# A change to a kernel

A Trainium2 kernel in raw Bass. Each change is traced through the code before it is run; then its result is given, and at the end why.

## The inputs

From the reference program:

~~~python
D_MODEL = 1024
BATCH = 1
SEQ = 256
DEPTH = 2
CTX_LEN = 256
GRID_W = 64
HEAD_DIM = 64
N_Q_HEADS = 4
N_KV_HEADS = 2
Q_PER_KV = N_Q_HEADS // N_KV_HEADS
Q_W = N_Q_HEADS * HEAD_DIM
KV_W = N_KV_HEADS * HEAD_DIM
FOURIER_GROUPS = 4
FOURIER_GROUP_W = 64
F_W = FOURIER_GROUPS * FOURIER_GROUP_W
N_BRANCH = 4
BRANCH_W = 256
IN_W = 3 * (Q_W + 2 * KV_W) + F_W + N_BRANCH * D_MODEL
Q_BLOCK = 128
WINDOW = 128
NA_KH_MAX = 8
NA_KW = 16
ROPE_THETA = 10000.0
N_EXPERTS = 16
EXPERT_FF = 1024
EC_CAPACITY = 2
N_MOD = 6
DN_ALPHA = (2 * DEPTH) ** 0.25
DN_BETA = (8 * DEPTH) ** -0.25
LN_EPS = 1e-6
RMS_EPS = 1e-6
NEG_INF = -1e30
DEEPNORM_ALPHA = (2 * DEPTH) ** 0.25
DEEPNORM_BETA = (8 * DEPTH) ** -0.25
LN_EPS_2 = 1e-5
CONV_CH = D_MODEL
CONV_WIDTH = 31
SSM_INNER = D_MODEL
SSM_HEAD_DIM = 64
SSM_HEADS = SSM_INNER // SSM_HEAD_DIM
SSM_GROUPS = 2
SSM_HPG = SSM_HEADS // SSM_GROUPS
SSM_STATE = 128
SSM_CONV = 4
SSM_CHUNK = 128
EVEN_MIX = CONV_CH + SSM_INNER
GLA_HEADS = 4
def setup_inputs(seed=0):
    out = dict(first_inputs(seed))
    for name, value in second_inputs(seed + 1).items():
        if name != "x":
            out[name + "_2"] = value
    return out
def setup_inputs(seed=0):
    import zlib
    import numpy as np
    out = dict(_drawn_inputs(seed))
    spreads = {}
    factors = {'ctx': 8.0,
     'c_ctx': 3.891,
     'b_mod': 8.0,
     'qk_gain': 8.0,
     'sink_logit': 64.0,
     'na_rpb': 8.0,
     'even_conv_b_2': 8.0,
     'even_conv_ln_g_2': 8.0,
     'even_conv_ln_b_2': 8.0,
     'even_ssm_conv_b_2': 8.0,
     'even_d_skip_2': 8.0,
     'even_ssm_norm_g_2': 8.0,
     'odd_b_gate_2': 5.736,
     'odd_head_norm_g_2': 25.251}
    for name, (base, spread) in spreads.items():
        noise = np.random.default_rng([zlib.crc32(name.encode()), seed]).standard_normal(out[name].shape)
        drawn = base * np.exp(spread * noise) if base else spread * noise
        out[name] = __import__('jax').numpy.asarray(drawn.astype(out[name].dtype))
    for name, factor in factors.items():
        out[name] = (out[name] * factor).astype(out[name].dtype)
    return out
~~~

## The kernel

This version passes the check below. Parts that the changes do not touch are left out, as marked.

~~~python
from contextlib import ExitStack
import numpy as np
import concourse.bass as bass
from concourse import mybir
F32 = mybir.dt.float32
U32 = mybir.dt.uint32
ALU = mybir.AluOpType
ACT = mybir.ActivationFunctionType
AX = mybir.AxisListType
P = 128
D = 1024
KT = D // P
S = 256
TB = S // P
UNIT = 2048
UC = UNIT // KT
RING = 8
DEPTH = 2
HD = 64
E = 16
CAP = 32
# ... lines 22 to 24 left out
CONV_W, SSM_W = 31, 4
SSM_HEADS = 16
GLA_CHUNK, GLA_TAU = 64, 16.0
MOD_UNITS = 6 * D // UC
EXPERT_UNITS = 12
GROUP = 4
GROUP_UNITS = GROUP * EXPERT_UNITS
def columns(widths):
    at, out = 0, {}
# ... lines 34 to 51 left out
        at, width = CON[name]
# ... lines 53 to 89 left out
def units_of(w):
    k, n = w.shape
    return w.reshape(k // D, KT, P, n // UC, UC).transpose(3, 0, 2, 1, 4).reshape(-1, P, UNIT)
def weight_stream(i):
    parts = [units_of(i["w_mod"][l]) for l in range(DEPTH)]
    for l in range(DEPTH):
        w_in = units_of(i["w_in"][l])
        parts.append(w_in[:7])
        for b in range(4):
            parts.append(w_in[7 + 4 * b:11 + 4 * b])
# ... lines 100 to 108 stand in the diff
        parts += [even[c:c + 1], even[4 + c:5 + c]]
    parts += [even[12:], even[8:12], units_of(i["even_w_out_2"][0])]
    for l in range(DEPTH):
# ... lines 112 to 120 left out
        at, width = VEC[name]
# ... lines 122 to 149 left out
class Count:
    def __init__(self, engine):
        self.engine, self.n, self.turn, self.per = engine, {}, None, {}
    def at(self, sem, more=1, less=0):
        self.skip(sem, more)
        value = self.n[sem.name] - less
        assert value > 0, sem.name
        per = self.per.get(sem.name, 0)
        return value if self.turn is None or not per else self.turn * per + value
    def skip(self, sem, more):
        self.n[sem.name] = self.n.get(sem.name, 0) + more
    def loop(self, times, per):
        return _Loop(self, times, per)
class _Loop:
    def __init__(self, count, times, per):
        self.count, self.times, self.per = count, times, {s.name: k for s, k in per}
# ... lines 166 to 169 left out
        c.turn, c.per = self.fori.__enter__(), self.per
# ... lines 171 to 178 left out
        c.turn, c.per = None, {}
        return done
def build(nc, ap, out):
    units = ap["units"]
    n_units = units.shape[0]
    with ExitStack() as ctx:
        def sb(name, *shape):
            return ctx.enter_context(nc.sbuf_tensor(name, [P, *shape], F32))
        def sem(name):
            return ctx.enter_context(nc.semaphore(name))
        ring = sb("ring", RING, UNIT)
        vec = sb("vec", NVEC)
        con = sb("con", NCON)
# ... lines 192 to 198 stand in the diff
        def uflat(x):
            return x[:, :, :].rearrange("p k n -> p (k n)")
        def V(name):
            at, width = VEC[name]
            return vec[:, at:at + width]
        def C(name, rows=P):
            at, width = CON[name]
            return con[0:rows, at:at + width]
        def part(at, *shape, of=arena, rows=P):
            n = int(np.prod(shape))
            v = of[0:rows, at:at + n]
            if len(shape) == 2:
                v = v.rearrange("p (a b) -> p a b", b=shape[1])
            if len(shape) == 3:
                v = v.rearrange("p (a b c) -> p a b c", b=shape[1], c=shape[2])
            if len(shape) == 4:
# ... lines 215 to 220 stand in the diff
        prob = [part(8704, 4, 512), part(10752, 4, 512)]
        probT = part(12800, 4, 512)
# ... lines 223 to 228 left out
        gate = part(4096, KT, 512)
        gated = [part(12800, 2, 512), part(13824, 2, 512)]
        sq1 = part(8704, KT, 512)
        xs = part(0, KT, E, 64)
        wsel = part(8192, 4, 512)
        acc = part(10240, KT, 512)
        y4 = part(14336, 2, D)
# ... lines 236 to 242 stand in the diff
        aff = part(19776, TB, 2, E)
        rowa, rowb, rowc = part(19840, S), part(20096, S), part(20352, S)
        rank = part(20608, TB, 2, E)
        top8 = part(20672, 4, 8)
        onesrow = part(20704, S)
        sq2 = part(0, KT, 512)
        cpad = part(0, KT, CONV_W - 1 + S)
# ... lines 250 to 257 stand in the diff
        cb = part(18708, 2, 384)
        decay = [part(19476, 384), part(19860, 384)]
        mask = [part(20244, 384), part(20628, 384)]
        sel = part(0, SSM_HEADS, P, rows=16)
        dtv, acs = small[0:16, 768:1024], small[0:16, 256:512]
        dts, dtc = small[0:16, 512:768], small[0:16, 0:256]
# ... lines 264 to 282 left out
        low = part(19456, S, rows=16)
        gmid = part(19712, 4, S)
        gend = part(20736, 4, 4)
        stat = small[:, 0:512]
        stat2 = small[:, 512:1024]
        tick = small[:, 1160:1161]
        es, nsink = small[:, 1140:1148], small[:, 1148:1156]
        mx, sums, rec = small[:, 1024:1032], small[:, 1032:1040], small[:, 1040:1048]
        inputs_loaded = sem("inputs_loaded")
        bias_loaded = sem("bias_loaded")
        memory_loaded = sem("memory_loaded")
        loaded = [sem(f"unit_loaded_{s}") for s in range(RING)]
        units_used = sem("units_used")
        products_taken = sem("products_taken")
        dve_step, act_step = sem("dve_step"), sem("act_step")
        pe_step = sem("pe_step")
        dve_to_pe = sem("operands_ready")
        dve_to_act = sem("arguments_ready")
        act_to_dve = sem("functions_ready")
        act_to_pe = sem("act_operands_ready")
        pe_to_dve = sem("sums_ready")
        pe_to_act = sem("blocks_ready")
# ... lines 305 to 318 left out
        hidden_ready = sem("hidden_ready")
        y_kept = sem("outputs_kept")
        scattered = sem("scattered")
        added = sem("scattered_added")
        xcur_ready = sem("expert_input_ready")
# ... lines 324 to 326 left out
        def _(sp):
# ... lines 328 to 344 left out
        def _(pool):
            for l in range(DEPTH):
                if l:
                    pool.wait_ge(normed, 2)
                for hd in range(4):
                    for b in range(TB):
                        for r in range(2):
                            at = ap["neighbours"][l, hd, 2 - 2 * b + r, 0:1]
                            src = bass.AP(at.tensor, at.offset, [[1, 64], [P, 4], [1, 64]])
# ... lines 354 to 358 left out
        def _(pe):
            count = Count(pe)
            at = count.at
            state = {"unit": 0, "product": 0}
            def unit():
                n = state["unit"]
                pe_wait_unit(n)
                state["unit"] += 1
                return ring[:, n % RING, :].rearrange("p (k c) -> p k c", c=UC)
# ... lines 368 to 373 left out
            def loop(times, body, per):
                assert body % RING == 0
                state["body"] = body
                return count.loop(times, per)
# ... lines 378 to 389 left out
            def project(rhs, n, tiles=2, groups=1, used=True):
                g = claim()
                for q in range(groups):
# ... lines 393 to 398 left out
                    last.then_inc(units_used, 1)
            def normalize(x, sq, n, taken=False):
                for src, ready, bank in ((x, dve_to_pe, 7), (sq, act_to_pe, 6)):
# ... lines 402 to 405 left out
                    for kt in range(KT):
                        last = nc.tensor.matmul(ps[:, bank, 0:n], ones, src[:, kt, 0:n],
                                                start=(kt == 0), stop=(kt == KT - 1))
# ... lines 409 to 424 stand in the diff
                batches = [(k, b) for k in range(3) for b in range(T // P)]
                def scores(n):
                    k, b = batches[n]
                    lat = b < TB
                    lo = 0 if lat else S
# ... lines 430 to 474 left out
            def layer(l):
# ... lines 476 to 551 left out
                rows = nb // TB * E
# ... lines 553 to 563 left out
                pe.wait_ge(act_to_pe, at(act_to_pe, 4))
# ... lines 565 to 573 left out
                for q in range(4):
                    for b in range(nb):
                        last = nc.tensor.transpose(ps[:, 4 + q, b * P:(b + 1) * P], wpick[:, b, q * P:(q + 1) * P], ident)
                    last.then_inc(pe_to_act, 1)
                pe.wait_ge(dve_to_pe, at(dve_to_pe, 4))
# ... lines 579 to 610 stand in the diff
                        pe.wait_ge(added, at(added, 0 if kt == 0 else 1, less=1))
                        for st in range(nb // TB):
                            last = nc.tensor.matmul(ps[:, 6 + kt % 2, st * S:(st + 1) * S],
                                                    y4[:, st, kt * P:(kt + 1) * P],
                                                    wsel[:, bass.ds(turn, 1), st * S:(st + 1) * S]
                                                    .rearrange("p a n -> p (a n)"), start=True, stop=True)
                        last.then_inc(scattered, 1)
# ... lines 618 to 672 left out
            def even_mixer():
# ... lines 674 to 701 left out
                def spread(n):
                    if n >= 2:
                        pe.wait_ge(decay_ready, at(decay_ready))
                    bank = ps[:, n % 2, :]
# ... lines 706 to 734 left out
            def odd_mixer():
# ... lines 736 to 770 left out
                for c in range(3):
                    for hd in range(4):
# ... lines 773 to 775 left out
                        lo = c % 2 * GLA_CHUNK
# ... lines 777 to 812 left out
        def _(act):
            count = Count(act)
            at = count.at
            def link(instruction):
                instruction.then_inc(act_step, 1)
                act.wait_ge(act_step, at(act_step))
            A = nc.scalar.activation
# ... lines 820 to 827 left out
            def normalize(x, sq, n, tiles, gain, shift, signal=True):
                act.wait_ge(dve_to_act, at(dve_to_act))
                A(sq[:, :, 0:n], x[:, :, 0:n], ACT.Square).then_inc(act_to_pe, 1)
                inverse_roots(stat2[:, 0:n])
                act.wait_ge(dve_to_act, at(dve_to_act))
                for kt in range(KT):
                    last = A(tiles[:, kt, 0:n], x[:, kt, 0:n], ACT.Identity, bias=shift[:, kt:kt + 1],
                             scale=gain[:, kt:kt + 1])
                if signal:
                    last.then_inc(normed, 1)
# ... lines 838 to 844 stand in the diff
                batches = [(k, b) for k in range(3) for b in range(T // P)]
                def exps(n):
                    k, b = batches[n]
                    lo = 0 if b < TB else S
                    m = mx[:, n % 2 * 4:n % 2 * 4 + 4]
                    act.wait_ge(dve_to_act, at(dve_to_act))
# ... lines 851 to 857 left out
                for n, (k, b) in enumerate(batches):
                    if n + 1 < len(batches):
                        exps(n + 1)
                    lo = 0 if b < TB else S
                    if l or n:
                        act.wait_ge(mixed, at(mixed, 0))
                    for hd in range(4):
                        act.wait_ge(turned, at(turned))
                        A(probT[:, hd, lo:512], ps[:, 4 + hd % 2, lo:512], ACT.Copy).then_inc(turned_kept, 1)
                    count.skip(mixed, 1)
            def layer(l):
# ... lines 869 to 871 left out
                act.wait_ge(dve_to_act, at(dve_to_act))
                A(nsq[:, 0:2, 0:T], qk[:, 0:2, 0:T], ACT.Square)
                A(nsq[:, 2:4, :], qk[:, 2:4, :], ACT.Square).then_inc(act_to_pe, 1)
# ... lines 875 to 877 left out
                for br in range(4):
                    if br:
                        act.wait_ge(dve_to_act, at(dve_to_act))
                    for c in range(4):
# ... lines 882 to 888 stand in the diff
                count.skip(units_used, 4)
                state["product"] += 4
                normalize(u, sq1, T, h, V("ln1_g")[:, l * KT:], V("ln1_b")[:, l * KT:])
                act.wait_ge(dve_to_act, at(dve_to_act))
                A(logit[:, 0:nb, :], logit[:, 0:nb, :], ACT.Exp).then_inc(act_to_dve, 1)
                for b in range(nb):
                    for half in range(2):
                        act.wait_ge(pe_to_act, at(pe_to_act))
                        A(htok[:, b, half * 512:(half + 1) * 512], ps[:, 4 + (2 * b + half) % 4, :], ACT.Copy)\
                            .then_inc(act_to_pe, 1)
                for q in range(4):
                    act.wait_ge(pe_to_act, at(pe_to_act))
# ... lines 901 to 916 stand in the diff
                layer(l)
            def latent_norm(n):
                normalize(t1, t2, S, h, V("ln_g")[:, n * KT:], V("ln_b")[:, n * KT:])
            def memory_attention():
                count.skip(units_used, 12)
                state["product"] += 12
                for b in range(TB):
                    act.wait_ge(dve_to_act, at(dve_to_act))
# ... lines 925 to 927 left out
                    last.then_inc(act_to_dve, 1)
                    act.wait_ge(pe_to_act, at(pe_to_act))
                    A(xpT[:, :, :], ps[:, 2:4, :].rearrange("p a (b n) -> p (a b) n", n=P), ACT.Copy)\
                        .then_inc(act_to_pe, 1)
                count.skip(units_used, 4)
                state["product"] += 4
            def even_mixer():
                A(nega, V("a_log")[0:16, :], ACT.Exp)
                act.wait_ge(dve_to_act, at(dve_to_act))
                A(dtc, dts, ACT.Exp, scale=-1.0).then_inc(act_to_dve, 1)
                act.wait_ge(dve_to_act, at(dve_to_act))
                A(dts, acs, ACT.Ln).then_inc(act_to_dve, 1)
                for c in range(4):
                    act.wait_ge(units_used, at(units_used, 2))
                    g = 2 * ((state["product"] + 1) % 4)
# ... lines 943 to 949 stand in the diff
                    act.wait_ge(units_used, at(units_used))
# ... lines 951 to 961 stand in the diff
                    A(decay[n % 2][:, S:384], ps[:, n % 2, S:384], ACT.Exp, bias=acsT[:, 16 + n:17 + n])\
                        .then_inc(decay_ready, 1)
                act.wait_ge(dve_to_act, at(dve_to_act))
                A(t2, mixin[:, KT:, :], ACT.Square).then_inc(act_to_pe, 1)
# ... lines 966 to 968 left out
            def odd_mixer():
                count.skip(units_used, 8)
                state["product"] += 8
                for c in range(4):
                    act.wait_ge(units_used, at(units_used))
                    g = 2 * (state["product"] % 4)
# ... lines 975 to 981 stand in the diff
                act.wait_ge(dve_to_act, at(dve_to_act))
                A(qt, eb, ACT.Exp)
                A(ktl, eb, ACT.Exp, scale=-1.0)
                A(kend, gmid, ACT.Exp)
                A(gend, eb.rearrange("p h (c n) -> p h c n", n=GLA_CHUNK)[:, :, :, GLA_CHUNK - 1], ACT.Exp)\
                    .then_inc(act_to_dve, 1)
                act.wait_ge(pe_to_act, at(pe_to_act))
                A(kendT, ps[:, 0:2, :].rearrange("p b (h n) -> p (b h) n", n=P), ACT.Copy).then_inc(act_to_pe, 1)
                act.wait_ge(dve_to_act, at(dve_to_act))
                A(t2, go, ACT.Square).then_inc(act_to_pe, 1)
# ... lines 992 to 1006 left out
        def _(dve):
            count = Count(dve)
            at = count.at
            def link(instruction):
                instruction.then_inc(dve_step, 1)
                dve.wait_ge(dve_step, at(dve_step))
            v = nc.vector
            state = {"product": 0}
            def product(more=1):
                dve.wait_ge(units_used, at(units_used, more))
                g = 2 * (state["product"] % 4)
                state["product"] += 1
                return g
            def taken(instruction, n=1):
                instruction.then_inc(products_taken, n)
            def wide(x, shape, axis=1):
                return x.unsqueeze(axis).broadcast_to(shape)
            def normalize(x, n, eps):
                dve.wait_ge(pe_to_dve, at(pe_to_dve))
                link(v.tensor_scalar(stat[:, 0:n], ps[:, 7, 0:n], 1.0 / D, None, ALU.mult))
                v.tensor_tensor(x[:, :, 0:n], x[:, :, 0:n], wide(stat[:, 0:n], [P, KT, n]), ALU.subtract).then_inc(dve_to_act, 1)
# ... lines 1028 to 1030 left out
                mark().then_inc(dve_to_pe, 1)
                dve.wait_ge(inverses_ready, at(inverses_ready))
                v.tensor_tensor(x[:, :, 0:n], x[:, :, 0:n], wide(stat2[:, 0:n], [P, KT, n]), ALU.mult).then_inc(dve_to_act, 1)
            def modulate(l, chunk, streams):
                for kt in range(KT):
                    for st in range(streams):
                        last = v.tensor_scalar(u[:, kt, st * S:(st + 1) * S], h[:, kt, st * S:(st + 1) * S],
                                               mod[:, l * 48 + (chunk + 1) * 8 + kt, st:st + 1],
                                               mod[:, l * 48 + chunk * 8 + kt, st:st + 1], ALU.mult, ALU.add)
                last.then_inc(dve_to_pe, 1)
            def mark():
# ... lines 1042 to 1069 stand in the diff
                def maxima(n):
                    k, b = batches[n]
                    lo = 0 if b < TB else S
                    m = mx[:, n % 2 * 4:n % 2 * 4 + 4]
# ... lines 1074 to 1080 left out
                    last.then_inc(dve_to_act, 1)
# ... lines 1082 to 1089 left out
                for n, (k, b) in enumerate(batches):
                    lo = 0 if b < TB else S
# ... lines 1092 to 1104 left out
            def layer(l):
# ... lines 1106 to 1146 left out
                rows = bias.rearrange("p a (r c) -> p (a r) c", c=64)
# ... lines 1148 to 1150 left out
                mark().then_inc(dve_to_pe, 1)
                for br in range(4):
                    for c in range(4):
# ... lines 1154 to 1165 stand in the diff
                        if br == 0:
                            last = v.tensor_tensor(m, e, ps[:, g:g + 2, 0:T], ALU.mult)
                            taken(last)
# ... lines 1169 to 1173 left out
                    if br < 3:
                        settle()
                        mark().then_inc(dve_to_act, 1)
# ... lines 1177 to 1207 left out
                src = ra
                for r, dst in enumerate((rb, rc, rb, rc)):
                    link(v.max(top8[0:R, r, :], src))
                    link(v.match_replace(dst, top8[0:R, r, :], src, -1.0))
                    src = dst
# ... lines 1213 to 1232 left out
                for kt in range(KT):
                    for st in range(ns):
                        dve.wait_ge(pe_to_dve, at(pe_to_dve))
                        v.tensor_scalar(xs[:, kt, :, st * CAP:(st + 1) * CAP],
                                        ps[:, (kt * ns + st) % 4, :].rearrange("p (e n) -> p e n", n=CAP),
                                        mod[:, l * 48 + 32 + kt, st:st + 1], mod[:, l * 48 + 24 + kt, st:st + 1],
                                        ALU.mult, ALU.add).then_inc(dve_to_pe, 1)
                slots = CAP * ns
                mark().then_inc(dve_to_act, 1)
                dve.wait_ge(units_used, at(units_used, 0, less=-1))
                last = v.memset(acc[:, :, 0:T], 0.0)
                if l == 0:
# ... lines 1245 to 1267 stand in the diff
                        v.tensor_tensor(acc[:, kt, 0:T], acc[:, kt, 0:T], ps[:, 6 + kt % 2, 0:T], ALU.add)\
                            .then_inc(added, 1)
                dve.wait_ge(added, 2 + (l + 1) * KT * E // GROUP)
# ... lines 1271 to 1322 left out
            def even_mixer():
# ... lines 1324 to 1326 left out
                v.tensor_scalar(dtv, ps[0:16, 7, 0:S], V("dt_bias")[0:16, :], None, ALU.add).then_inc(dve_to_pe, 1)
                settle()
                link(v.tensor_scalar(dts, dtv, -1.0, None, ALU.mult))
                v.tensor_tensor(dts, dtv, dts, ALU.max).then_inc(dve_to_act, 1)
                dve.wait_ge(act_to_dve, at(act_to_dve))
# ... lines 1332 to 1341 stand in the diff
                link(v.scalar_tensor_tensor(dtv, dtv, 0.0, dts, ALU.max, ALU.add))
                link(v.tensor_scalar(dtc, dtv, nega, -1.0, ALU.mult, ALU.mult))
                link(v.memset(dts, 1.0))
                link(v.tensor_tensor_scan(acs, dts, dtc, 0.0, ALU.mult, ALU.add))
# ... lines 1346 to 1350 left out
                def convolve(n):
                    for _ in range(n):
                        c, w = steps.pop(0)
                        for j in range(2):
                            t = 2 * c + j
                            src, k = cpad[:, t, w:w + S], conv_w[:, t * CONV_W + w:t * CONV_W + w + 1]
                            if w == 0:
                                ins = v.tensor_scalar(conv[:, t, :], src, k, conv_b[:, t:t + 1], ALU.mult, ALU.add)
                            else:
                                dve.wait_ge(dve_step, at(dve_step, 0, less=1))
                                ins = v.scalar_tensor_tensor(conv[:, t, :], src, k, conv[:, t, :], ALU.mult, ALU.add)
                            ins.then_inc(dve_step, 1)
                            count.skip(dve_step, 1)
                for c in range(4):
# ... lines 1365 to 1372 stand in the diff
                    if c:
                        convolve(14)
                for c in range(6):
                    g = product()
                    taken(v.tensor_copy(xpad[:, 2 * c:2 * c + 2, SSM_W - 1:], ps[:, g:g + 2, 0:S]))
                    convolve(8)
# ... lines 1379 to 1386 stand in the diff
                    convolve(8)
                sb_, sw = V("ssm_conv_b"), V("ssm_conv_w")
                for w in range(SSM_W):
                    for t in range(12):
                        src, k = xpad[:, t, w:w + S], sw[:, t * SSM_W + w:t * SSM_W + w + 1]
                        if w == 0:
                            ins = v.tensor_scalar(xbc[:, t, :], src, k, sb_[:, t:t + 1], ALU.mult, ALU.add)
                        else:
                            dve.wait_ge(dve_step, at(dve_step, 0, less=11))
                            ins = v.scalar_tensor_tensor(xbc[:, t, :], src, k, xbc[:, t, :], ALU.mult, ALU.add)
                        ins.then_inc(dve_step, 1)
                        count.skip(dve_step, 1)
                dve.wait_ge(dve_step, at(dve_step, 0))
                mark().then_inc(dve_to_act, 1)
                convolve(len(steps))
# ... lines 1402 to 1412 stand in the diff
                v.tensor_copy(dtT, ps[:, 5, 0:32])
                link(v.tensor_scalar(acsT, ps[:, 5, 32:64], -1.0, None, ALU.mult))
                mark().then_inc(dve_to_pe, 1)
# ... lines 1416 to 1422 left out
                def gate_pair(t):
                    dve.wait_ge(head_done, at(head_done, 2))
                    y = mixin[:, KT + t, :]
                    v.scalar_tensor_tensor(y, xbc[:, t, :], V("d_skip")[:, t:t + 1], ps[:, 2 + t % 2, 0:S],
                                           ALU.mult, ALU.add).then_inc(y_tile_kept, 1)
# ... lines 1428 to 1440 left out
                v.tensor_scalar(r2, ps[:, 6:8, 0:S], 1.0 / 512, EPS2, ALU.mult, ALU.add).then_inc(variances_ready, 1)
# ... lines 1442 to 1448 left out
            def odd_mixer():
# ... lines 1450 to 1454 left out
                for c in range(4):
                    g = product()
                    taken(v.tensor_copy(gv[:, :, c * UC:(c + 1) * UC], ps[:, g:g + 2, 0:S]))
# ... lines 1458 to 1464 stand in the diff
                        mark().then_inc(dve_to_act, 1)
                dve.wait_ge(pe_to_dve, at(pe_to_dve))
# ... lines 1467 to 1471 left out
                v.tensor_tensor(en, logg, en, ALU.max).then_inc(dve_to_act, 1)
                dve.wait_ge(act_to_dve, at(act_to_dve))
# ... lines 1474 to 1546 left out
~~~

## The check

Each version is built for the chip and then run in the instruction-level simulator with its race detector on. The run must end, and the outputs must be finite and agree with the reference within bounds. A version can fail by a data race, a semaphore race, a deadlock, NaN or inf, wrong values, a read of memory that it has not written, or a refusal by the build. The simulator fills memory that was never written with NaN and refuses most reads of bytes that still belong to an earlier tile.

## Change 1, to the kernel above

~~~diff
--- before.py
+++ after.py
@@ -100,9 +100,7 @@
             parts.append(i["w_branch"][l, b].reshape(1, 2, P, D).transpose(0, 2, 1, 3).reshape(1, P, UNIT))
         parts.append(units_of(i["w_out"][l]))
         for e in range(E):
-            gate, up = units_of(i["w_gate"][l, e]), units_of(i["w_up"][l, e])
-            for c in range(4):
-                parts += [gate[c:c + 1], up[c:c + 1]]
+            parts += [units_of(i["w_gate"][l, e]), units_of(i["w_up"][l, e])]
             parts.append(units_of(i["w_down"][l, e]))
     even = units_of(i["even_w_in_2"][0][:, :4608])
     for c in range(4):
@@ -192,7 +190,6 @@
         h = sb("h", KT, 2 * S)
         u = sb("u", KT, 2 * S)
         mod = sb("mod", DEPTH * 48, 2)
-        cs = sb("cs", KT, 2)
         small = sb("small", 1216)
         arena = sb("arena", 21504)
         ps = ctx.enter_context(nc.psum_tensor("ps", [P, 8, 512], F32))
@@ -215,6 +212,8 @@
                 v = v.rearrange("p (a b c d) -> p a b c d", b=shape[1], c=shape[2], d=shape[3])
             return v
         ident, ones = C("ident"), C("ones")
+        cs = part(0, KT, 32)
+        mrow = [part(256, UC), part(512, UC)]
         qk = part(0, 12, 512)
         val = part(6144, 4, 384)
         four = part(7680, 2, 512)
@@ -236,7 +235,8 @@
         htok = part(14336, 4, D)
         hid = part(18432, KT, 64)
         xcur = part(18944, KT, 64)
-        eneg = part(19456, 2, 128)
+        sg = part(19456, 2, UC)
+        hv = part(19968, 2, UC)
         pick = part(10240, 4, 512)
         wpick = part(12288, 4, 512)
         logit = part(19712, 4, E)
@@ -250,8 +250,8 @@
         conv = part(2288, KT, S)
         zed = part(4336, KT, S)
         xpad = part(6384, 12, SSM_W - 1 + S)
-        xneg = part(6384, 12, S)
-        egate = part(19476, 2, S)
+        xsig = part(6384, 12, S)
+        sig = part(19476, 2, S)
         xbc = part(9492, 12, S)
         mixin = part(12564, 2 * KT, S)
         xdt = part(16660, TB, D)
@@ -409,16 +409,20 @@
                     last.then_inc(pe_to_dve, 1)
                 pe.wait_ge(dve_to_pe, at(dve_to_pe))
             pe.wait_ge(dve_to_pe, at(dve_to_pe))
-            with loop(DEPTH * MOD_UNITS // 8, 8, [(dve_to_pe, 1)]):
-                pe.wait_ge(dve_to_pe, at(dve_to_pe))
-                for q in range(8):
-                    w = unit()
-                    for j in range(2):
-                        for kt in range(KT):
-                            last = nc.tensor.matmul(ps[:, q // 4, (q % 4 * 2 + j) * 2:(q % 4 * 2 + j) * 2 + 2],
-                                                    w[:, kt, j * P:(j + 1) * P], cs[:, kt, :],
+            with loop(DEPTH * MOD_UNITS // 8, 8, [(dve_to_pe, 3)]):
+                for n in range(2):
+                    w = [unit() for _ in range(4)]
+                    for kt in range(KT):
+                        for q in range(4):
+                            last = nc.tensor.matmul(ps[32 * q:32 * (q + 1), n, 0:UC], cs[:, kt, :], w[q][:, kt, :],
                                                     start=(kt == 0), stop=(kt == KT - 1))
-                    last.then_inc(units_used, 1)
+                    last.then_inc(units_used, 4)
+                pe.wait_ge(dve_to_pe, at(dve_to_pe, 3))
+                for t in range(2):
+                    for n in range(2):
+                        last = nc.tensor.transpose(ps[:, 2, t * UC + n * P:t * UC + (n + 1) * P],
+                                                   mrow[n][:, t * P:(t + 1) * P], ident)
+                last.then_inc(pe_to_dve, 1)
             after_loop(DEPTH * MOD_UNITS // 8, 8)
             pe.wait_ge(dve_to_pe, at(dve_to_pe))
             def attend(l, T):
@@ -579,32 +583,35 @@
                 pe.wait_ge(act_to_pe, at(act_to_pe, 4))
                 slots = CAP * nb // TB
                 if l == 0:
-                    pe.wait_ge(hidden_ready, at(hidden_ready, 2))
                     pe.wait_ge(y_kept, at(y_kept))
                     count.skip(added, 2)
-                with loop(E // GROUP, GROUP_UNITS, [(hidden_ready, 4 * GROUP), (y_kept, GROUP), (added, KT),
-                                                    (xcur_ready, GROUP)]) as turn:
+                beside = P // slots
+                pairs = 4 // beside
+                with loop(E // GROUP, GROUP_UNITS, [(hidden_ready, pairs * GROUP), (y_kept, GROUP), (added, KT),
+                                                    (xcur_ready, GROUP), (act_to_pe, pairs * GROUP)]) as turn:
+                    def chunks(bank, lo, lhsT):
+                        w = [unit() for _ in range(beside)]
+                        for kt in range(KT):
+                            for j in range(beside):
+                                last = nc.tensor.matmul(ps[j * slots:(j + 1) * slots, bank, lo:lo + UC],
+                                                        lhsT[:, kt, 0:slots], w[j][:, kt, :],
+                                                        start=(kt == 0), stop=(kt == KT - 1))
+                        last.then_inc(units_used, beside)
                     for e4 in range(GROUP):
                         pe.wait_ge(xcur_ready, at(xcur_ready))
-                        for c in range(4):
-                            pe.wait_ge(hidden_ready, at(hidden_ready, 0 if c == 0 else 1, less=1))
-                            for up in range(2):
-                                w = unit()
-                                for j in range(2):
-                                    for kt in range(KT):
-                                        last = nc.tensor.matmul(ps[:, 2 * (c % 2) + up, j * slots:(j + 1) * slots],
-                                                                w[:, kt, j * P:(j + 1) * P], xcur[:, kt, 0:slots],
-                                                                start=(kt == 0), stop=(kt == KT - 1))
-                                last.then_inc(units_used, 1)
-                        pe.wait_ge(hidden_ready, at(hidden_ready))
+                        for up in range(2):
+                            for p in range(pairs):
+                                chunks(2 * up + (p if pairs > 1 else e4 % 2), 0, xcur)
+                        for p in range(pairs):
+                            pe.wait_ge(hidden_ready, at(hidden_ready))
+                            for t in range(2):
+                                last = nc.tensor.transpose(ps[:, 0 if p else 4, t * P:(t + 1) * P],
+                                                           hv[:, p, t * P:(t + 1) * P], ident)
+                            last.then_inc(pe_to_act, 1)
+                        pe.wait_ge(act_to_pe, at(act_to_pe, pairs))
                         pe.wait_ge(y_kept, at(y_kept, 0))
-                        for c in range(4):
-                            w = unit()
-                            for kt in range(KT):
-                                last = nc.tensor.matmul(ps[0:slots, 4 + c // 2, c % 2 * UC:(c % 2 + 1) * UC],
-                                                        hid[:, kt, 0:slots], w[:, kt, :],
-                                                        start=(kt == 0), stop=(kt == KT - 1))
-                            last.then_inc(units_used, 1)
+                        for p in range(pairs):
+                            chunks(5, p * UC, hid)
                         count.skip(y_kept, 1)
                     pe.wait_ge(y_kept, at(y_kept, 0))
                     for kt in range(KT):
@@ -838,7 +845,8 @@
                 else:
                     link(last)
             act.wait_ge(inputs_loaded, 48)
-            A(cs[:, :, :], V("c").rearrange("p (k s) -> p k s", s=2), ACT.Exp, scale=-1.0).then_inc(act_to_dve, 1)
+            act.wait_ge(dve_to_act, at(dve_to_act))
+            A(cs[:, :, 0:2], V("c").rearrange("p (k s) -> p k s", s=2), ACT.Sigmoid).then_inc(act_to_dve, 1)
             count.skip(units_used, DEPTH * MOD_UNITS)
             state = {"turned": 0, "product": 0, "mixed": 0}
             def attend(l, T):
@@ -882,7 +890,7 @@
                         g = 2 * (state["product"] % 4)
                         state["product"] += 1
                         act.wait_ge(units_used, at(units_used))
-                        A(gate[:, 2 * c:2 * c + 2, 0:T], ps[:, g:g + 2, 0:T], ACT.Exp, scale=-1.0)\
+                        A(gate[:, 2 * c:2 * c + 2, 0:T], ps[:, g:g + 2, 0:T], ACT.Sigmoid)\
                             .then_inc(act_to_dve, 1)
                     count.skip(units_used, 1)
                     state["product"] += 4
@@ -901,16 +909,22 @@
                     A(wsel[:, q, 0:T], ps[:, 4 + q, 0:T], ACT.Copy).then_inc(act_to_pe, 1)
                 slots = CAP * nb // TB
                 act.wait_ge(dve_to_act, at(dve_to_act))
-                with count.loop(E // GROUP, [(units_used, GROUP_UNITS)]) as turn:
+                beside = P // slots
+                pairs = 4 // beside
+                with count.loop(E // GROUP, [(units_used, GROUP_UNITS), (pe_to_act, pairs * GROUP)]) as turn:
                     for e4 in range(GROUP):
                         act.wait_ge(units_used, at(units_used, 0, less=4))
                         A(xcur[:, :, 0:slots], xs[:, :, bass.ds(turn * GROUP + e4, 1), 0:slots]
                           .rearrange("p k a s -> p k (a s)"), ACT.Copy).then_inc(xcur_ready, 1)
-                        for c in range(4):
-                            act.wait_ge(units_used, at(units_used))
-                            A(eneg[:, c % 2, 0:2 * slots], ps[:, 2 * (c % 2), 0:2 * slots], ACT.Exp, scale=-1.0)\
-                                .then_inc(act_to_dve, 1)
-                            count.skip(units_used, 1)
+                        for p in range(pairs):
+                            act.wait_ge(units_used, at(units_used, beside))
+                            A(sg[:, p, :], ps[:, p if pairs > 1 else e4 % 2, 0:UC], ACT.Sigmoid).then_inc(act_to_dve, 1)
+                        count.skip(units_used, 4)
+                        for p in range(pairs):
+                            act.wait_ge(pe_to_act, at(pe_to_act))
+                            A(hid[:, 2 * beside * p:2 * beside * (p + 1), 0:slots].rearrange("p (j t) s -> p t j s", t=2),
+                              ps[:, 0 if p else 4, 0:UC].rearrange("p (t j s) -> p t j s", t=2, s=slots), ACT.Copy)\
+                                .then_inc(act_to_pe, 1)
                         count.skip(units_used, 4)
                 normalize(u, sq2, T, h, V("ln2_g")[:, l * KT:], V("ln2_b")[:, l * KT:])
             for l in range(DEPTH):
@@ -943,7 +957,7 @@
                     state["product"] += 2
                     if c:
                         act.wait_ge(dve_to_act, at(dve_to_act))
-                    A(egate, ps[:, g:g + 2, 0:S], ACT.Exp, scale=-1.0).then_inc(act_to_dve, 1)
+                    A(sig, ps[:, g:g + 2, 0:S], ACT.Sigmoid).then_inc(act_to_dve, 1)
                 count.skip(units_used, 6)
                 state["product"] += 6
                 for c in range(4):
@@ -951,11 +965,11 @@
                     g = 2 * (state["product"] % 4)
                     state["product"] += 1
                     act.wait_ge(dve_to_act, at(dve_to_act))
-                    A(egate, ps[:, g:g + 2, 0:S], ACT.Exp, scale=-1.0).then_inc(act_to_dve, 1)
+                    A(sig, ps[:, g:g + 2, 0:S], ACT.Sigmoid).then_inc(act_to_dve, 1)
                 act.wait_ge(dve_to_act, at(dve_to_act))
-                A(xneg, xbc[:, :, :], ACT.Exp, scale=-1.0).then_inc(act_to_dve, 1)
+                A(xsig, xbc[:, :, :], ACT.Sigmoid).then_inc(act_to_dve, 1)
                 normalize(conv, t2, S, mixin, V("conv_ln_g"), V("conv_ln_b"), signal=False)
-                A(conv, mixin[:, 0:KT, :], ACT.Exp, scale=-1.0).then_inc(act_to_dve, 1)
+                A(conv, mixin[:, 0:KT, :], ACT.Sigmoid).then_inc(act_to_dve, 1)
                 for n in range(SSM_HEADS):
                     act.wait_ge(pe_to_act, at(pe_to_act))
                     A(decay[n % 2][:, 0:S], ps[:, n % 2, 0:S], ACT.Exp, bias=acsT[:, n:n + 1])
@@ -975,7 +989,7 @@
                     state["product"] += 1
                     if c:
                         act.wait_ge(dve_to_act, at(dve_to_act))
-                    A(gmid[:, 0:2, :], ps[:, g:g + 2, 0:S], ACT.Exp, scale=-1.0).then_inc(act_to_dve, 1)
+                    A(gmid[:, 0:2, :], ps[:, g:g + 2, 0:S], ACT.Sigmoid).then_inc(act_to_dve, 1)
                 act.wait_ge(dve_to_act, at(dve_to_act))
                 link(A(en, en, ACT.Exp, scale=-1.0))
                 A(en, en, ACT.Ln, bias=1.0).then_inc(act_to_dve, 1)
@@ -1042,28 +1056,30 @@
                 return v.tensor_copy(tick, ident[:, 0:1])
             def settle():
                 link(mark())
-            def sigmoid(e):
-                link(v.tensor_scalar(e, e, 1.0, None, ALU.add))
-                link(v.reciprocal(e, e))
             dve.wait_ge(inputs_loaded, 48)
+            v.memset(cs, 0.0).then_inc(dve_to_act, 1)
             dve.wait_ge(act_to_dve, at(act_to_dve))
-            sigmoid(cs[:, :, :])
-            v.tensor_tensor(cs[:, :, :], cs[:, :, :], V("c").rearrange("p (k s) -> p k s", s=2), ALU.mult).then_inc(dve_to_pe, 2)
-            with count.loop(DEPTH * MOD_UNITS // 8, [(units_used, 8)]) as turn:
-                dve.wait_ge(units_used, at(units_used, 8))
-                v.tensor_tensor(
-                    mod[:, bass.ds(turn * 16, 16), :].rearrange("p (h t) s -> p h t s", h=2),
-                    ps[:, 0:2, 0:16].rearrange("p h (t s) -> p h t s", s=2),
-                    wide(V("b_mod")[:, bass.ds(turn * 16, 16)].rearrange("p (h t) -> p h t", h=2), [P, 2, 8, 2], 3),
-                    ALU.add).then_inc(dve_to_pe, 1)
-            dve.wait_ge(dve_to_pe, 2 + DEPTH * MOD_UNITS // 8)
+            v.tensor_tensor(cs[:, :, 0:2], cs[:, :, 0:2], V("c").rearrange("p (k s) -> p k s", s=2), ALU.mult)\
+                .then_inc(dve_to_pe, 2)
+            with count.loop(DEPTH * MOD_UNITS // 8, [(units_used, 8), (pe_to_dve, 1)]) as turn:
+                for n in range(2):
+                    dve.wait_ge(units_used, at(units_used, 4))
+                    v.tensor_copy(mrow[n], ps[:, n, 0:UC]).then_inc(dve_to_pe, 1)
+                dve.wait_ge(pe_to_dve, at(pe_to_dve))
+                for t in range(2):
+                    last = v.tensor_tensor(
+                        mod[:, bass.ds(turn * 16, 16), :].rearrange("p (g t) s -> p t g s", t=2)[:, t, :, :],
+                        ps[:, 2, t * UC:(t + 1) * UC].rearrange("p (g s) -> p g s", s=32)[:, :, 0:2],
+                        wide(V("b_mod")[:, bass.ds(turn * 16, 16)].rearrange("p (g t) -> p t g", t=2)[:, t, :],
+                             [P, 8, 2], 2), ALU.add)
+                last.then_inc(dve_to_pe, 1)
+            dve.wait_ge(dve_to_pe, 2 + 3 * (DEPTH * MOD_UNITS // 8))
             for l in range(DEPTH):
                 for chunk in (1, 4):
                     m = mod[:, l * 48 + chunk * 8:l * 48 + chunk * 8 + 8, :]
                     last = v.tensor_scalar(m, m, 1.0, None, ALU.add)
             link(last)
             v.tensor_scalar(nsink, V("sink"), -1.0, None, ALU.mult)
-            v.memset(mx[:, 0:1], 0.0).then_inc(hidden_ready, 2)
             v.memset(mx[:, 1:2], 0.0).then_inc(y_kept, 1)
             def attend(l, T):
                 batches = [(k, b) for k in range(3) for b in range(T // P)]
@@ -1154,12 +1170,7 @@
                         state["product"] += 1
                         dve.wait_ge(units_used, at(units_used))
                         dve.wait_ge(act_to_dve, at(act_to_dve))
-                        e = gate[:, 2 * c:2 * c + 2, 0:T]
-                        a = v.tensor_scalar(e, e, 1.0, None, ALU.add)
-                        a.then_inc(products_taken, 1)
-                        settle()
-                        v.reciprocal(e, e)
-                    settle()
+                        mark().then_inc(products_taken, 1)
                     for c in range(4):
                         g = product(1 if c == 0 else 0)
                         e, m = gate[:, 2 * c:2 * c + 2, 0:T], merged[:, 2 * c:2 * c + 2, 0:T]
@@ -1245,23 +1256,26 @@
                     last.then_inc(added, 2)
                 else:
                     link(last)
-                with count.loop(E // GROUP, [(units_used, GROUP_UNITS), (act_to_dve, 4 * GROUP), (scattered, KT),
-                                            (dve_step, 3 * 4 * GROUP)]):
+                beside = P // slots
+                pairs = 4 // beside
+                with count.loop(E // GROUP, [(units_used, GROUP_UNITS), (act_to_dve, pairs * GROUP), (scattered, KT),
+                                             (dve_step, pairs * GROUP)]):
                     for e4 in range(GROUP):
-                        for c in range(4):
-                            e = eneg[:, c % 2, 0:2 * slots]
+                        for p in range(pairs):
                             dve.wait_ge(act_to_dve, at(act_to_dve))
-                            link(v.tensor_scalar(e, e, 1.0, None, ALU.add))
-                            link(v.reciprocal(e, e))
-                            link(v.tensor_tensor(e, e, ps[:, 2 * (c % 2), 0:2 * slots], ALU.mult))
-                            dve.wait_ge(units_used, at(units_used, 2))
-                            v.tensor_tensor(hid[:, 2 * c:2 * c + 2, 0:slots], e.rearrange("p (j n) -> p j n", j=2),
-                                            ps[:, 2 * (c % 2) + 1, 0:2 * slots].rearrange("p (j n) -> p j n", j=2),
+                            link(v.tensor_tensor(sg[:, p, :], sg[:, p, :], ps[:, p if pairs > 1 else e4 % 2, 0:UC],
+                                                 ALU.mult))
+                        for p in range(pairs):
+                            dve.wait_ge(units_used, at(units_used, beside + (4 if p == 0 else 0)))
+                            v.tensor_tensor(hv[:, p, :], sg[:, p, :], ps[:, 2 + (p if pairs > 1 else e4 % 2), 0:UC],
                                             ALU.mult).then_inc(hidden_ready, 1)
                         dve.wait_ge(units_used, at(units_used, 4))
                         for st in range(ns):
-                            last = v.tensor_copy(y4[CAP * e4:CAP * (e4 + 1), st, :].rearrange("p (a n) -> p a n", a=2),
-                                                 ps[CAP * st:CAP * (st + 1), 4:6, :])
+                            for j in range(beside):
+                                src = ps[j * slots + CAP * st:j * slots + CAP * (st + 1), 5, 0:pairs * UC]
+                                last = v.tensor_copy(y4[CAP * e4:CAP * (e4 + 1), st, :]
+                                                     .rearrange("p (a j n) -> p a j n", j=beside, n=UC)[:, :, j, :],
+                                                     src.rearrange("p (a n) -> p a n", n=UC))
                         last.then_inc(y_kept, 1)
                     for kt in range(KT):
                         dve.wait_ge(scattered, at(scattered))
@@ -1332,10 +1346,10 @@
                 v.tensor_scalar(acs, dtc, 1.0, None, ALU.add).then_inc(dve_to_act, 1)
                 dve.wait_ge(act_to_dve, at(act_to_dve))
                 link(v.tensor_scalar(acs, acs, -1.0, None, ALU.add))
-                egate16 = part(20244, S, rows=16)
-                link(v.tensor_scalar(egate16, acs, 0.0, None, ALU.is_equal))
-                link(v.tensor_tensor(acs, acs, egate16, ALU.add))
-                link(v.tensor_tensor(dts, dts, egate16, ALU.add))
+                unit16 = part(20244, S, rows=16)
+                link(v.tensor_scalar(unit16, acs, 0.0, None, ALU.is_equal))
+                link(v.tensor_tensor(acs, acs, unit16, ALU.add))
+                link(v.tensor_tensor(dts, dts, unit16, ALU.add))
                 link(v.reciprocal(acs, acs))
                 link(v.tensor_tensor(dts, dts, acs, ALU.mult))
                 link(v.tensor_tensor(dts, dts, dtc, ALU.mult))
@@ -1365,8 +1379,7 @@
                     g = product(2)
                     gg = product(0)
                     dve.wait_ge(act_to_dve, at(act_to_dve))
-                    sigmoid(egate)
-                    v.tensor_tensor(cpad[:, 2 * c:2 * c + 2, CONV_W - 1:], egate, ps[:, g:g + 2, 0:S], ALU.mult)\
+                    v.tensor_tensor(cpad[:, 2 * c:2 * c + 2, CONV_W - 1:], sig, ps[:, g:g + 2, 0:S], ALU.mult)\
                         .then_inc(products_taken, 2)
                     settle()
                     mark().then_inc(dve_to_act, 1)
@@ -1379,8 +1392,7 @@
                 for c in range(4):
                     g = product()
                     dve.wait_ge(act_to_dve, at(act_to_dve))
-                    sigmoid(egate)
-                    taken(v.tensor_tensor(zed[:, 2 * c:2 * c + 2, :], egate, ps[:, g:g + 2, 0:S], ALU.mult))
+                    taken(v.tensor_tensor(zed[:, 2 * c:2 * c + 2, :], sig, ps[:, g:g + 2, 0:S], ALU.mult))
                     settle()
                     if c < 3:
                         mark().then_inc(dve_to_act, 1)
@@ -1402,11 +1414,9 @@
                 dve.wait_ge(dve_step, at(dve_step, 0))
                 mark().then_inc(dve_to_pe, 1)
                 dve.wait_ge(act_to_dve, at(act_to_dve))
-                sigmoid(xneg)
-                link(v.tensor_tensor(xbc[:, :, :], xbc[:, :, :], xneg, ALU.mult))
+                link(v.tensor_tensor(xbc[:, :, :], xbc[:, :, :], xsig, ALU.mult))
                 normalize(conv, S, EPS2)
                 dve.wait_ge(act_to_dve, at(act_to_dve))
-                sigmoid(conv)
                 v.tensor_tensor(mixin[:, 0:KT, :], mixin[:, 0:KT, :], conv, ALU.mult)
                 v.tensor_copy(sel, wide(ident[0:16, 0:16], [16, 16, P], 2))
                 dve.wait_ge(pe_to_dve, at(pe_to_dve))
@@ -1458,7 +1468,6 @@
                 for c in range(4):
                     g = product()
                     dve.wait_ge(act_to_dve, at(act_to_dve))
-                    sigmoid(gmid[:, 0:2, :])
                     taken(v.tensor_tensor(gout[:, 2 * c:2 * c + 2, :], gmid[:, 0:2, :], ps[:, g:g + 2, 0:S], ALU.mult))
                     settle()
                     if c < 3:
~~~

### Trace

1. Hunks in order.
- `weight_stream`: expert units become gate 0-3, up 0-3, down 0-3.
- `cs` moves to `part(0, KT, 32)`; `mrow` at 256 and 512.
- `eneg` becomes `sg` (19456..19968) and `hv` (19968..20480); `xsig`, `sig`, `unit16` are renames.
- PE mod loop: column tiles `ps[32*q:32*(q+1), n, 0:UC]`, transposes into bank 2; `dve_to_pe` 3 per trip, `pe_to_dve` 1.
- PE expert loop: `chunks`, banks 0-3 gate/up, transposes to banks 4 and 0, down into bank 5; `hidden_ready`, `act_to_pe`, `pe_to_act`.
- ACT: Sigmoid replaces Exp; new `dve_to_act` wait; `hid` copies from PSUM.
- DVE: `sigmoid` removed, `cs` memset, mod loop rewritten, `hidden_ready` seed removed, `mark()` on `products_taken`, new `y4` copies.

2. `cs`. DVE memsets it and increments `dve_to_act`; ACT waits, writes columns 0:2, increments `act_to_dve`; DVE multiplies and raises `dve_to_pe` to 2. PE waits for 1. Columns 2:32 hold zeros, so the stationary operand is fully written.

3. Mod loop counts, 6 trips. PE's counter is 1 on entry, and `at(dve_to_pe, 3)` gives 4+3·turn: 4, 7, ..., 19. DVE raises the value to 2, then 3 and 4 (the `mrow` copies), then 5 (the add). So 4 means both copies are done, and 7 is the second copy of trip 1. The final value is 2+18=20, which matches `dve.wait_ge(dve_to_pe, 2 + 3*6)`. PE's wait after the loop is 19+1=20.
Can trip t+1's matmuls overwrite banks 0 and 1 early? They follow the wait that covers both copies. Can the transposes overwrite bank 2 under the previous add? The wait at 7 includes the 5 from the add's last instruction; the first add (t=0) carries no increment and is covered only by DVE queue order before it. `mrow` is rewritten after `dve.wait_ge(pe_to_dve)`, which follows the transposes. DVE reads bank 0 at `units_used` 4 while PE writes bank 1, a different bank.

4. Mod values. Row 32q+s of `mrow[n]` is stream s of unit 4n+q. After the transpose the column is t·256+n·128+32q+s, so g=4n+q. The `mod` index is 2g+t, the same as unit·2+j before. Four groups open in one bank sit in different quadrants, which the Trainium skill, "PSUM — Partial Sum Buffer", states are independent. Four ring slots are taken at a time out of 8, and `then_inc(units_used, 4)` frees them; the body of `pe_wait_unit` is left out.

5. Expert shapes. Layer 0: slots 64, beside 2, pairs 2. Layer 1, if nb=2: slots 32, beside 4, pairs 1. The line that sets nb is left out. With B the count at expert start, ACT waits B+2 and B+4, then skips 4 and 4, total 12. DVE waits B+6 and B+8 (`beside + 4`, then `beside`), then B+12. For pairs 1, ACT waits B+4 and DVE waits B+8 and B+12. `xcur` is rewritten at B−4, the end of the previous up units. PE's `act_to_pe` counter takes `pairs` per expert, as ACT increments. `hidden_ready` starts at 0 and both sides count `pairs` per expert. No wait is unsatisfiable.

6. Hidden index. Partition j·slots+s, column c of `hv[:, p]` is feature (p·beside+j)·256+c. The tile is 2·beside·p+2j+t, matching `"p (j t) s -> p t j s"`. The down output unit p·beside+j matches `(a j n)` in `y4`.

7. Bank 0, layer 0: is the p=1 transpose safe against the readers of gate p=0? ACT's Sigmoid precedes `act_to_dve`, DVE's multiply is linked, and `hidden_ready` follows. The next expert's gate matmul into bank 0 comes after `pe.wait_ge(act_to_pe, at(act_to_pe, pairs))`, which covers ACT's copy out of bank 0. Banks 1-3 are covered by the `hidden_ready` waits. Bank 5 is guarded by `pe.wait_ge(y_kept, at(y_kept, 0))`. Bank 4's first transpose follows the `act_to_pe` wait of 4 for the `wsel` copies.

8. `sg` and `hv` reuse. ACT rewrites `sg[:, p]` after gate units of the next expert, which PE issues after `hidden_ready` of this one. DVE rewrites `hv` after up units that follow the transposes and the `act_to_pe` wait. `hid` is rewritten by ACT after `pe_to_act` of the next expert, whose transposes follow the down matmuls on PE. All three have a chain.

9. `sg`/`hv` overlap `logit` (19712), `aff` (19776), `rowa`-`rowc` (19840..20608); `eneg` ended at 19712 and overlapped none. First write of `sg`: ACT after `act.wait_ge(dve_to_act, ...)`, signalled by `mark()` after the `xs` loop, and after gate units. The `xs` instructions wait on `pe_to_dve` from gather matmuls that follow the routing. The routing lines that last read those rows are left out. In layer 1 the routing writes come after a full normalise and attention, through chains of waits. No printed line shows a conflict.

10. Gate loop: `mark().then_inc(products_taken, 1)` with `settle()` removed. `mark()` writes `tick`. Four of them now run in a row, c=0..3, each after waits on `units_used` and `act_to_dve` only. Does anything order write c against write c+1 of `tick`? Mark c increments `products_taken`, which PE waits on in `claim()`. With four bank pairs (`product % 4`), product c+1 waits for the product four earlier, so it does not depend on mark c. DVE itself does not wait on `products_taken`. In the old code each mark came from `settle()`, that is `link(mark())`, and the printed pattern `settle()` then `mark().then_inc(...)` has the previous mark linked. An unlinked mark followed by a later `settle()` appears in the passing code too, for instance in `even_mixer`, where `mark().then_inc(dve_to_act, 1)` is followed a trip later by `settle()`; there the DVE first waits `act_to_dve` from the ACT instruction that waited on that mark, so a chain exists. At line `mark().then_inc(dve_to_pe, 1)` before the branch loop, the next mark follows `units_used`, which PE raises after that signal. The new marks c and c+1 have no such chain: they are two writes of the same four bytes, ordered only by the queue. The Trainium skill, "VectorE: DVE Perf Modes", warns about same-engine read-after-write without a semaphore; for write-after-write it does not say. The value written is identical, but the check is on ordering.

11. Data in that loop. `gate` is read by the multiply after all four `act_to_dve` waits, so the removed settles cost nothing there. The removed `sigmoid` links elsewhere leave multiplies directly behind their `act_to_dve` waits. In `even_mixer`, `conv` is read after that wait as well.

12. Weighing. Counts, banks and indices close in steps 2-8. The one pair with no semaphore chain is the run of `tick` writes in step 10, met in layer 0, branch 0, on every schedule, and the printed code elsewhere chains such marks. Same-engine write-after-write may be accepted as queue-ordered, in which case the riskiest access is the bank 0 transpose, closed by `hidden_ready` and `act_to_pe`. The expected outcome is a data race on `tick`, with a pass a close second.

Verdict before the run: it fails with a data race (chance of passing: 45 in 100).

### Result

The version failed with a data race.

~~~text
RaceCondition: Single-core race (core 0)
WRITE(small) without proper synchronization with prior op WRITE(small) which is DVE instruction #155, but this WRITE is only synchronized with DVE instructions through #154.
Prior Instruction I-7810 : DVE TensorCopy wait:S[functions_ready]>=2 out=[dt.float32@small_set+1160:[[1216, 128], [1, 1]]] in=[dt.float32@con_set:[[3552, 128], [1, 1]]]  update:S[products_taken]++1
Current Instruction I-7813 : DVE TensorCopy wait:S[functions_ready]>=3 out=[dt.float32@small_set+1160:[[1216, 128], [1, 1]]] in=[dt.float32@con_set:[[3552, 128], [1, 1]]]  update:S[products_taken]++1
~~~

## Trying a fix

Step 10 found it. `I-7810` and `I-7813` are the `mark().then_inc(products_taken, 1)` of consecutive gate products, waiting for `functions_ready` 2 and 3. Both write `tick`, `small` column 1160, and no DVE wait between them covers DVE #155. The last one would leave a later `settle()` equally exposed.

~~~diff
--- before.py
+++ after.py
@@ -1171,5 +1171,7 @@
                         dve.wait_ge(units_used, at(units_used))
                         dve.wait_ge(act_to_dve, at(act_to_dve))
-                        mark().then_inc(products_taken, 1)
+                        e = gate[:, 2 * c, 0:1]
+                        v.tensor_scalar(e, e, 1.0, None, ALU.mult).then_inc(products_taken, 1)
+                        settle()
                     for c in range(4):
                         g = product(1 if c == 0 else 0)
~~~

The release now rides on a rewrite of one gate column with its own value, after the `act_to_dve` wait, so it touches no `tick`. Each `settle()` write is linked before the next one, and the last link precedes the gate multiply. `products_taken` still gets one increment per product, and `dve_step` is counted by `link`. The main risk is a fault further on: the `sg` and `hv` regions over the routing rows, the column tiles, or the expert counts. Chance of passing: 77 in 100.

The patched version passed the check.

The run confirms the fault at the gate marks and nothing about a chip, where the patched version was not run. The patch cures it but orders more than needed: `settle()` is back in each pass, although the release no longer writes `tick`. One linked instruction after the fourth pass would order the rewritten `gate` columns before the multiply that reads them. The patch gives up the removal of the `settle()` in each pass, but keeps that of the one after the loop. "equally exposed" guesses at the body of `claim()`: the branch products reuse the four bank pairs, so `units_used` likely follows the last mark's `products_taken`.

## Why change 1 failed

The message shows the rule for VectorE: a write needs a semaphore chain from the earlier write of the same bytes or an explicit drain between them, even on one engine. Before the change this loop wrote `tick` only through `settle()`, whose `link` waits on `dve_step`. Only the checker is shown to object: both copies write `ident[:, 0:1]`, and no printed line reads `tick`, so the order that the patch adds between the `tick` writes protects no value in the printed code. The Trainium skill, "PSUM — Partial Sum Buffer", calls the VectorE queue strict FIFO.

The trace in hindsight. Step 10 decided it, with the right cause. The message settles step 12's doubt: queue order between two VectorE writes of the same bytes does not satisfy the check. The patched version keeps the first `mod` add without an increment (step 3) and the overlap of `sg` and `hv` with the routing rows (step 9); the simulator accepts both, which settles nothing about the chip. Resting on left-out lines, among others: step 4 (`pe_wait_unit`), step 5 (nb), step 9 (the routing reads) and step 10 (the wait inside `claim()`, and PE's order after the `dve_to_pe` mark). The trace named no second fault.

To carry over. When a change drops a `settle()` or a `link`, as here where `mark()` replaces real work, list the consecutive writes of the same bytes, those of a scratch column included. Check that each pair has a semaphore chain, an explicit drain between them or different bytes, since this check does not accept VectorE queue order between them.
